# A change to a kernel

A Trainium2 kernel in raw Bass. Each change is traced through the code before it is run; then its result is given, and at the end why.

## The inputs

From the reference program:

~~~python
D_MODEL = 1024
BATCH = 1
SEQ = 256
DEPTH = 1
SSM_WIDTH = D_MODEL // 2
SSM_GROUP = 16
SSM_GROUPS = SSM_WIDTH // SSM_GROUP
SSM_STATE = 64
DT_MIN = 1e-3
DT_MAX = 1e-1
ATTN_HEADS = 8
HEAD_DIM = 64
ATTN_WIDTH = ATTN_HEADS * HEAD_DIM
MOBA_BLOCK = 256
MOBA_TOPK = 3
Q_CHUNK = 64
ROPE_THETA = 500000.0
ROT_DIM = HEAD_DIM // 4
IN_WIDTH = SSM_WIDTH + 3 * ATTN_WIDTH + 2 * D_MODEL
N_EXPERTS = 32
TOP_K = 4
D_FF = D_MODEL
SWIGLU_LIMIT = 7.0
SWIGLU_ALPHA = 1.702
EXPERT_ROWS = 256
RMS_EPS = 1e-5
kernel_name = 'hybrid_s5_moba_moe_block'
_drawn_inputs = setup_inputs
def setup_inputs(seed: int = 0) -> dict:
    key = jax.random.key(seed)
    ks = jax.random.split(key, 32)
    f32 = jnp.float32
    L, D, G, P, C = DEPTH, D_MODEL, SSM_GROUPS, SSM_STATE, SSM_GROUP
    def nrm(k, shape, scale):
        return jax.random.normal(k, shape, f32) * scale
    u01 = jax.random.uniform(ks[8], (L, G), f32)
    return {
        'x': nrm(ks[0], (BATCH, SEQ, D), 1.0),
        'c': nrm(ks[1], (BATCH, D), 1.0),
        'w_ada': nrm(ks[2], (L, D, 6 * D), D ** -0.5),
        'b_ada': nrm(ks[3], (L, 6 * D), 0.01),
        'g_mix': 1.0 + nrm(ks[4], (L, D), 0.01),
        'w_in': nrm(ks[5], (L, D, IN_WIDTH), D ** -0.5),
        'ssm_a_re': -0.5 + nrm(ks[6], (L, G, P), 0.01),
        'ssm_a_im': math.pi * jnp.arange(P, dtype=f32) + nrm(ks[7], (L, G, P), 0.01),
        'ssm_log_dt': math.log(DT_MIN) + u01 * (math.log(DT_MAX) - math.log(DT_MIN)),
        'ssm_b_re': nrm(ks[9], (L, G, P, C), (2 * C) ** -0.5),
        'ssm_b_im': nrm(ks[10], (L, G, P, C), (2 * C) ** -0.5),
        'ssm_c_re': nrm(ks[11], (L, G, C, P), (2 * P) ** -0.5),
        'ssm_c_im': nrm(ks[12], (L, G, C, P), (2 * P) ** -0.5),
        'ssm_d': nrm(ks[13], (L, SSM_WIDTH), 1.0),
        'w_glu': nrm(ks[14], (L, SSM_WIDTH, 2 * D), SSM_WIDTH ** -0.5),
        'w_attn_o': nrm(ks[15], (L, ATTN_WIDTH, D), ATTN_WIDTH ** -0.5),
        'w_out': nrm(ks[16], (L, D, D), D ** -0.5),
        'g_ffn': 1.0 + nrm(ks[17], (L, D), 0.01),
        'w_router': nrm(ks[18], (L, D, N_EXPERTS), D ** -0.5),
        'b_router': nrm(ks[19], (L, N_EXPERTS), 0.01),
        'w_gu': nrm(ks[20], (L, N_EXPERTS, D, 2 * D_FF), D ** -0.5),
        'b_gu': nrm(ks[21], (L, N_EXPERTS, 2 * D_FF), 0.01),
        'w_down': nrm(ks[22], (L, N_EXPERTS, D_FF, D), D_FF ** -0.5),
        'b_down': nrm(ks[23], (L, N_EXPERTS, D), 0.01),
        'g_final': 1.0 + nrm(ks[24], (D,), 0.01),
    }
def setup_inputs(seed=0):
    import zlib
    import numpy as np
    out = dict(_drawn_inputs(seed))
    spreads = {}
    factors = {'g_mix': 6.193,
     'ssm_a_re': 64.0,
     'ssm_log_dt': 20.947,
     'ssm_b_re': 22.472,
     'ssm_b_im': 32.195,
     'ssm_c_re': 25.152,
     'ssm_c_im': 22.018,
     'b_gu': 40.565,
     'b_down': 56.534,
     'g_final': 33.396,
     'ssm_a_im': 5.989,
     'g_ffn': 6.719,
     'b_router': 6.316}
    for name, (base, spread) in spreads.items():
        noise = np.random.default_rng([zlib.crc32(name.encode()), seed]).standard_normal(out[name].shape)
        drawn = base * np.exp(spread * noise) if base else spread * noise
        out[name] = jnp.asarray(drawn.astype(out[name].dtype))
    for name, factor in factors.items():
        out[name] = (out[name] * factor).astype(out[name].dtype)
    return out
~~~

## The kernel

This version passes the check below. Parts that the changes do not touch are left out, as marked.

~~~python
from contextlib import ExitStack
import numpy as np
import concourse.bass as bass
from concourse import mybir
F32 = mybir.dt.float32
I32 = mybir.dt.int32
ALU = mybir.AluOpType
ACT = mybir.ActivationFunctionType
AX = mybir.AxisListType
P = 128
D = 1024
T = 256
TT = T // P
KD = D // P
W = D // 2
KW = W // P
HEADS, HD = 8, 64
G, N, C = 32, 64, 16
ST = G * N // P
EXPERTS, TOPK = 32, 4
CAP = 64
OVER = 15
ITEMS = EXPERTS + OVER
COLS = ITEMS + 1
SLOTS = 12
# ... lines 26 to 28 left out
THETA = 500000.0
HALF = HD // 8
# ... lines 31 to 38 stand in the diff
def constants():
    c = np.zeros((P, C_ALL), np.float32)
    p = np.arange(P)
# ... lines 42 to 44 left out
    turned = (p % HD < 2 * HALF)[:, None]
# ... lines 46 to 53 left out
    past = np.where(p[None, :] <= p[:, None], 0.0, -1e30)
    c[:, C_CAUSAL:C_CAUSAL + P] = past
    c[:, C_CAUSAL + 2 * P:C_CAUSAL + 3 * P] = past
# ... lines 57 to 63 stand in the diff
    c[:, C_MC:C_MC + 2] = (p % (2 * C) // C)[:, None] == np.arange(2)
    return c
def build(nc, x, c, w_ada, b_ada, g_mix, w_in, a_re, a_im, log_dt, b_re, b_im, c_re, c_im, ssm_d,
# ... lines 67 to 69 left out
    def sb(name, shape, dt=F32):
        return ctx.enter_context(nc.sbuf_tensor(name, shape, dt))
# ... lines 72 to 74 left out
    x_tok = sb("x_tok", [P, TT, D])
    xn_tok = sb("xn_tok", [P, TT, D])
    hT = sb("hT", [P, KD, T])
    cst = sb("cst", [P, C_ALL])
    ones = sb("ones", [P, P])
    cols = sb("cols", [P, R_ALL])
    mod = sb("mod", [P, 6 * KD])
# ... lines 82 to 85 left out
    stat = sb("stat", [P, 4, TT])
    ident = cst[:, C_ID:C_ID + P]
    zone = sb("zone", [P, 19456])
    at = [0]
    def cut(n):
        at[0] += n
        assert at[0] <= zone.shape[1]
        return zone[:, at[0] - n:at[0]]
# ... lines 94 to 101 left out
    gbT = cut(KD * T).rearrange("p (m t) -> p m t", m=KD)
    z = cut(4 * 512).rearrange("p (b r n) -> p b r n", b=2, r=2)
# ... lines 104 to 110 stand in the diff
    modrow = [gbT.rearrange("p m t -> p (m t)")[:, 512 * j:512 * j + 512] for j in (1, 2, 3)]
    gluT = ecos.rearrange("p s t -> p (s t)")[:, 0:KW * T].rearrange("p (m t) -> p m t", m=KW)
# ... lines 113 to 125 left out
    sprm = sb("sprm", [P, 5, ST])
    blk = z.rearrange("p b r n -> p (b r n)")
# ... lines 128 to 161 stand in the diff
    arrived = [sem(f"arrived{s}") for s in range(SLOTS)]
    w_used = sem("w_used")
    names = """x_in ident_in const_in rows_in ssm_in bc_in late_in out_stored aside2 aside3 aside6 aside7 aside9
        aside10 aside11 ones_set cols_up cols_sb cond_set ssm_rows sprm_up sprm_sb Bblk_set Cblk0_set
        Cblk1_set BT_up CT0_up CT1_up BT_sb CT0_sb CT1_sb phases modrow_sb modT_up mod1_sb sq1 xn1 xT_up
# ... lines 167 to 176 stand in the diff
        count = [0]
        def link(ins):
            count[0] += 1
            ins.then_inc(s, 1)
            eng.wait_ge(s, count[0])
# ... lines 182 to 214 left out
    PRE = len(order)
# ... lines 216 to 227 left out
    first_behind = [KD + sum(BEHIND.get(m, 0) for m in range(n)) for n in range(16)]
# ... lines 229 to 234 stand in the diff
             9: None,
             10: hT.rearrange("p k t -> p (k t)"), 11: xn_tok.rearrange("p i d -> p (i d)")}
    ring0 = [j for j in range(SLOTS) if j not in aside]
# ... lines 238 to 242 left out
    with nc.Block() as block:
        @block.sync
        def _(sp):
            sp.dma_start(rows[R_C:R_C + KD, :], c.rearrange("a (k p) -> (a k) p", p=P)).then_inc(S["rows_in"], 16)
# ... lines 247 to 251 left out
            for n, src in enumerate(pieces):
                if n >= SLOTS:
                    sp.wait_ge(w_used, n - SLOTS + 1)
                sp.dma_start(slot(n, src.shape[1]), src).then_inc(arrived[n % SLOTS], 16)
                if n == KD:
                    sp.dma_start(cst[:, P:], const[:, P:]).then_inc(S["const_in"], 16)
                    for r, (b, cc) in enumerate(((b_re, c_re), (b_im, c_im))):
                        sp.dma_start(b_in[:, r], b[0].rearrange("(s q) p c -> (q p) s c", q=2)).then_inc(S["bc_in"], 16)
                        sp.dma_start(c_in[:, r], cc[0].rearrange("(m g) c p -> (g c) m p", m=KW)).then_inc(S["bc_in"], 16)
                if n == 3:
                    sp.dma_start(x_tok[:, :, :], x[0].rearrange("(i p) d -> p i d", p=P)).then_inc(S["x_in"], 16)
# ... lines 263 to 269 stand in the diff
                if j == 9:
                    for k, dst in enumerate(halves):
                        sp.dma_start(dst, src[:, k, :]).then_inc(S["aside9"], 16)
                else:
                    sp.dma_start(aside[j].rearrange("p (k n) -> p k n", k=src.shape[1]), src).then_inc(S[f"aside{j}"], 16)
            def ringed(n, e, j):
                src = expert_piece(e, j)
                sp.dma_start(slot(n, src.shape[1]), src).then_inc(arrived[n % SLOTS], 16)
            for n, j in enumerate(ring0):
                sp.wait_ge(w_used, PRE + n - SLOTS + 1)
# ... lines 280 to 292 left out
            sp.wait_ge(S["logit_up"], TT)
            beside(10)
            sp.wait_ge(S["xr_set"], TT)
            beside(11)
            for j in range(SLOTS - RING0, SLOTS):
                sp.wait_ge(w_used, PRE + ring0[j - (SLOTS - RING0)] + 1)
                ringed(PRE + RING0 + j, 1, j)
            def expert_load(item, e):
                for j in range(SLOTS):
                    sp.wait_ge(w_used, item * SLOTS + (PRE + j - SLOTS + 1))
# ... lines 303 to 309 stand in the diff
                    with sp.If(i < count):
                        expert_load(i, sp.value_load(itab[0:1, bass.ds(i, 1)], min_val=0, max_val=EXPERTS - 1))
            for i in range(TT):
                sp.wait_ge(S["fin_out"], i + 1)
                sp.dma_start(out[0, P * i:P * i + P, :], x_tok[:, i, :]).then_inc(S["out_stored"], 16)
            sp.wait_ge(S["out_stored"], 16 * TT)
        @block.tensor
        def _(pe):
            mm = nc.tensor.matmul
            def take(n):
                pe.wait_ge(arrived[n % SLOTS], 16 * (n // SLOTS + 1))
# ... lines 321 to 431 left out
            def scores(h):
# ... lines 433 to 439 left out
                mm(ps[:, 7, P:3 * P], qT[a:a + HD, m, P:T], kT[a:a + HD, m, :], start=True, stop=True,
                   skip_group_check=True).then_inc(S["sc_up"], 1)
            def weigh(h):
# ... lines 443 to 448 left out
                mm(ps[a:a + HD, 7, 0:T], v_tok[:, 0, HD * h:HD * h + HD], probT[:, 0:T], start=True, stop=False,
                   skip_group_check=True)
                mm(ps[a:a + HD, 7, P:T], v_tok[:, 1, HD * h:HD * h + HD], probT[:, T:3 * P], start=False, stop=True,
                   skip_group_check=True).then_inc(S["o_up"], 1)
# ... lines 453 to 475 left out
            for n in range(2):
# ... lines 477 to 482 left out
                last.then_inc(w_used, 1)
                if n == 0:
                    pe.wait_ge(S["bu_read"], KW * 2)
                else:
# ... lines 487 to 494 stand in the diff
                take(place["glu", n])
                w = slot(place["glu", n], 4)
                if n < 2:
                    pe.wait_ge(S["row_sb"], n + 1)
# ... lines 499 to 504 left out
                last.then_inc(w_used, 1)
            def router_columns(i):
                pe.wait_ge(S["xn2"], i + 1)
                pe.wait_ge(S["ya_set"], 2)
                for k in range(KD):
                    last = nc.tensor.transpose(ps[:, 2 * i + k // 4, P * (k % 4):P * (k % 4) + P], xn_tok[:, i, P * k:P * k + P], ident)
# ... lines 511 to 517 stand in the diff
                        a = P * i + CAP * h
                        last = mm(ps[CAP * h:CAP * h + CAP, 4 + i, 0:EXPERTS], hT[:, k, a:a + CAP], wr[:, k, :],
                                  start=(k == 0), stop=(k == KD - 1), skip_group_check=True)
# ... lines 521 to 543 left out
            sel = rt[:, 0]
# ... lines 545 to 548 left out
            for a in (0, CAP):
# ... lines 550 to 557 stand in the diff
                        for c in range(3):
                            last = mm(ps[:, 2, CAP * f:CAP * f + CAP], xpart[:, c, i, P * f:P * f + P], pick[:, i, :],
                                      start=(i == 0 and c == 0), stop=(i == TT - 1 and c == 2), skip_group_check=True)
                last.then_inc(S["hg_up"], 1)
            pe.wait_ge(S["pick_set"], 1)
# ... lines 563 to 604 stand in the diff
                    pe.wait_ge(arrived[slot_of[j]], i * 16 + 16 * round_of[j])
                    return slot(PRE + RING0 + j, k)
                if j in ring0:
                    take(PRE + ring0.index(j))
                    return slot(PRE + ring0.index(j), k)
                pe.wait_ge(S[f"aside{j}"], 32 if j == 9 else 16)
# ... lines 611 to 619 stand in the diff
                    w = item_piece(i, j, first)
                    for b in range(2):
                        for h in range(2):
                            last = mm(ps[CAP * h:CAP * h + CAP, b, :], hg[:, j, :],
# ... lines 624 to 661 stand in the diff
            with pe.Fori(1, EXPERTS) as i:
                item(i)
            with pe.If(count > EXPERTS):
# ... lines 665 to 671 stand in the diff
            link = linker(act, S["lnA"])
# ... lines 673 to 678 left out
            nc.scalar.activation(ldt[:, :], ldt[:, :], ACT.Exp).then_inc(S["dt_set"], 1)
            act.wait_ge(S["lrdt_set"], 1)
            nc.scalar.activation(sprow[:, 0, :], sprow[:, 5, :], ACT.Exp).then_inc(S["mag_set"], 1)
            act.wait_ge(S["angle_set"], 1)
# ... lines 683 to 711 left out
            for g, dst in enumerate((qT, kT, uT, v_tok, gaT[:, 0:4, :], gaT[:, 4:8, :], gbT[:, 0:4, :], gbT[:, 4:8, :])):
# ... lines 713 to 715 left out
                if g == 0:
                    act.wait_ge(S["BT_up"], 1)
                    nc.scalar.copy(BT[:, :, :, :].rearrange("p r m n -> p (r m n)"), ps[:, 6:8, :].rearrange("p b n -> p (b n)")).then_inc(S["BT_sb"], 1)
# ... lines 719 to 726 left out
            act.wait_ge(S["y_skip"], KW)
# ... lines 728 to 736 stand in the diff
                if h == 1:
                    act.wait_ge(S["ya_set"], 1)
                b = 6 - 4 * h
                nc.scalar.activation(sigb, ps[:, b:b + 2, :].rearrange("p b (m t) -> p (b m) t", t=T), ACT.Sigmoid).then_inc(S["sigb_set"], 1)
# ... lines 741 to 749 stand in the diff
                nc.scalar.activation(squares, x_tok[:, i, :], ACT.Square, accum_out=stat[:, 0, i:i + 1]).then_inc(S["sqsum2"], 1)
                act.wait_ge(S["sqsum2"], i + 1)
                nc.scalar.activation(stat[:, 1, i:i + 1], stat[:, 0, i:i + 1], ACT.Sqrt, bias=stat[:, 3, 0:1], scale=1.0 / D).then_inc(S["sq2"], 1)
                act.wait_ge(S["x2T_up"], i + 1)
                for k in range(i * KD // 2, KD):
                    nc.scalar.activation(hT[:, k, P * i:P * i + P], ps[:, 2 * i + k // 4, P * (k % 4):P * (k % 4) + P], ACT.Identity,
                                         bias=mod[:, SH2 + k:SH2 + k + 1], scale=scale2[:, k:k + 1]).then_inc(S["h2_sb"], 1)
                nc.scalar.copy(xpart[:, 0, i], xn_tok[:, i, :]).then_inc(S["xh_set"], 1)
                act.wait_ge(S["xr_set"], i + 1)
                nc.scalar.copy(xpart[:, 1, i], gate_rest[:, i, :]).then_inc(S["xm_set"], 1)
            for i in range(TT):
# ... lines 761 to 782 stand in the diff
            with act.If(count > EXPERTS):
# ... lines 784 to 792 stand in the diff
                nc.scalar.activation(stat[:, 1, i:i + 1], stat[:, 0, i:i + 1], ACT.Sqrt, bias=stat[:, 3, 0:1], scale=1.0 / D).then_inc(S["sq3"], 1)
        @block.gpsimd
        def _(pool):
            nc.gpsimd.memset(ones[:, :], 1.0).then_inc(S["ones_set"], 1)
# ... lines 797 to 806 left out
            for j in range(8):
# ... lines 808 to 820 left out
                link(nc.gpsimd.tensor_tensor(xi, zr, sn, ALU.mult))
# ... lines 822 to 846 stand in the diff
            dve.wait_ge(S["cols_sb"], 1)
            dve.wait_ge(S["cond_half"], 1)
            link(V.tensor_tensor(cond[:, :], cond[:, :], cols[:, R_C:R_C + KD], ALU.mult))
            V.tensor_copy(condb[:, :, :], cond[:, :].unsqueeze(2).to_broadcast([P, KD, 32])).then_inc(S["cond_set"], 1)
            dve.wait_ge(S["dt_set"], 1)
# ... lines 852 to 861 left out
            V.tensor_tensor(two(row(5)), two(are[:, :]), dtb, ALU.mult).then_inc(S["lrdt_set"], 1)
# ... lines 863 to 871 left out
            V.tensor_scalar(row(6), row(6), float(np.float32(3.1415925)), -float(np.float32(3.1415925)), ALU.min, ALU.max).then_inc(S["angle_set"], 1)
# ... lines 873 to 901 left out
            V.scalar_tensor_tensor(scale1[:, :], mod[:, SC1:SC1 + KD], 1.0, cols[:, R_GMIX:R_GMIX + KD], ALU.add, ALU.mult).then_inc(S["scale1_set"], 1)
# ... lines 903 to 928 left out
            def rotary(n):
                dst = (qT, kT)[n]
# ... lines 931 to 954 left out
                V.tensor_tensor(zz[0], br, cs, ALU.mult).then_inc(S["turn"], 1)
                V.tensor_tensor(tz[0], bi, sn, ALU.mult).then_inc(S["turn"], 1)
                V.tensor_tensor(zz[1], bi, cs, ALU.mult).then_inc(S["turn"], 1)
# ... lines 958 to 960 left out
                V.tensor_tensor(zz[0], zz[0], tz[0], ALU.add).then_inc(S["turned"], 1)
                V.tensor_tensor(zz[1], zz[1], tz[1], ALU.subtract).then_inc(S["turned"], 1)
# ... lines 963 to 973 left out
                V.tensor_reduce(mx[:, b, 0:1], prob[:, 0:P], AX.X, ALU.max).then_inc(S["row_max"], 1)
                V.tensor_reduce(mx[:, b, 1:2], prob[:, P:3 * P], AX.X, ALU.max).then_inc(S["row_max"], 1)
# ... lines 976 to 979 left out
                V.tensor_scalar(prob[:, 0:P], prob[:, 0:P], mx[:, b, 2:3], None, ALU.mult).then_inc(S["probs_half"], 1)
# ... lines 981 to 1029 left out
                V.tensor_tensor(mergedT[:, m4, :], mergedT[:, m4, :], ybT[:, m4, :], ALU.add).then_inc(S["merged"], 1)
# ... lines 1031 to 1048 left out
            sel, pos, wgt, ex, eq, run = (rt[:, j] for j in range(6))
# ... lines 1050 to 1069 left out
            slots = cst[:, C_SLOT:C_SLOT + CAP]
            def choose(col):
                for t in range(TT):
                    last = V.tensor_scalar(pick[:, t, :], slots, posI[:, t, bass.ds(col, 1)], None, ALU.is_equal)
                    last.then_inc(S["pick_half" if t == 0 else "pick_set"], 1)
            choose(0)
            for i in range(TT):
                dve.wait_ge(S["ex_set"], i + 1)
                link(V.tensor_tensor(ex[:, i, :], ex[:, i, :], sel[:, i, :], ALU.mult))
# ... lines 1079 to 1086 stand in the diff
            def modulated(done):
                dve.wait_ge(S["hg_up"], done)
                V.tensor_tensor(hg, ps[:, 2, :].rearrange("p (f s) -> p f s", f=KD),
                                scale2[:, :].unsqueeze(2).to_broadcast([P, KD, CAP]), ALU.mult).then_inc(S["hg_half"], 1)
                dve.wait_ge(S["hg_half"], done)
# ... lines 1092 to 1140 stand in the diff
                dve.wait_ge(S["sig_set"], i + 1)
                V.tensor_tensor(gate, gate, sig, ALU.mult).then_inc(S["gate_s"], 1)
# ... lines 1143 to 1150 stand in the diff
                item(i)
            with dve.If(count > EXPERTS):
                with dve.Fori(EXPERTS, ITEMS) as i:
# ... lines 1154 to 1176 stand in the diff
_INS = ["x", "c", "w_ada", "b_ada", "g_mix", "w_in", "ssm_a_re", "ssm_a_im", "ssm_log_dt", "ssm_b_re", "ssm_b_im",
        "ssm_c_re", "ssm_c_im", "ssm_d", "w_glu", "w_attn_o", "w_out", "g_ffn", "w_router", "b_router", "w_gu", "b_gu",
# ... lines 1179 to 1190 left out
~~~

## The check

Each version is built for the chip and then run in the instruction-level simulator with its race detector on. The run must end, and the outputs must be finite and agree with the reference within bounds. A version can fail by a data race, a semaphore race, a deadlock, NaN or inf, wrong values, a read of memory that it has not written, or a refusal by the build. The simulator fills memory that was never written with NaN and refuses most reads of bytes that still belong to an earlier tile.

## Change 1, to the kernel above

~~~diff
--- before.py
+++ after.py
@@ -31,8 +31,8 @@
 TWO_PI = 2.0 * np.pi
 ROUND = 1.5 * 2.0 ** 23
 C_ID, C_COS, C_SIN, C_ROT, C_TRI, C_CAUSAL = 0, 128, 384, 640, 768, 896
-C_SLOT, C_TRI32, C_ID32, C_Q, C_E, C_MB, C_MC = 1280, 1344, 1376, 1408, 1424, 1425, 1427
-C_ALL = 1429
+C_SLOT, C_TRI32, C_ID32, C_Q, C_E, C_MB, C_MC, C_SL = 1280, 1344, 1376, 1408, 1424, 1425, 1427, 1429
+C_ALL = 1430
 BF16 = mybir.dt.bfloat16
 R_C, R_GMIX, R_GFFN, R_ADA, R_D, R_ALL = 0, 8, 16, 24, 72, 76
 SH1, SC1, GT1, SH2, SC2, GT2 = (8 * j for j in range(6))
@@ -57,7 +57,8 @@
     c[:, C_SLOT:C_SLOT + CAP] = np.arange(1, CAP + 1)
     e = np.arange(EXPERTS)
     c[:EXPERTS, C_TRI32:C_TRI32 + EXPERTS] = e[:, None] <= e[None, :]
-    c[:EXPERTS, C_ID32:C_ID32 + EXPERTS] = np.eye(EXPERTS)
+    c[:, C_ID32:C_ID32 + EXPERTS] = (p % EXPERTS)[:, None] == e[None, :]
+    c[:, C_SL] = p % CAP + 1
     c[:, C_Q:C_Q + OVER + 1] = np.arange(OVER + 1)
     c[:EXPERTS, C_E] = e
     c[:, C_MB:C_MB + 2] = (p // N)[:, None] == np.arange(2)
@@ -104,7 +105,7 @@
     BT = cut(2 * KW * P).rearrange("p (r m n) -> p r m n", r=2, m=KW)
     CT = cut(2 * KW * P).rearrange("p (r m n) -> p r m n", r=2, m=KW)
     gates = z.rearrange("p b r n -> p (b r n)")
-    gate_mix, gate_ffn = gates[:, 0:D], gates[:, D:2 * D]
+    gate_mix, gate_ffn = gates[:, 0:D], gates[:, D:D + D // 2]
     xs = sb("xs", [P, 2, 2, 512])
     tmp = sb("tmp", [P, 2, 512])
     ptmp = sb("ptmp", [P, 512])
@@ -128,34 +129,33 @@
     Bblk = blk[:, 0:1024].rearrange("p (r s q c) -> p r s q c", r=2, s=ST, q=2)
     Cblk = blk[:, 1024:2048].rearrange("p (r m q n) -> p r m q n", r=2, m=KW, q=2)
     at[0] = 0
-    acc = cut(TT * D).rearrange("p (i n) -> p i n", i=TT)
+    gate_rest = cut(TT * D).rearrange("p (i n) -> p i n", i=TT)
     hg = cut(KD * CAP).rearrange("p (f s) -> p f s", f=KD)
     gate, up, sig = cut(D // 2), cut(D // 2), cut(D // 2)
     act_ = cut(D // 2)
     actT = cut(D // 2).rearrange("p (j h s) -> p j h s", j=4, h=2)
     ysb = cut(D // 2)
-    pickw = cut(2 * TT * P).rearrange("p (i h n) -> p i h n", i=TT, h=2)
-    pickwT = cut(2 * T).rearrange("p (h t) -> p h t", h=2)
+    poswt = cut(2 * T)
+    pickwT = cut(T)
+    at[0] = 6656
     pick = cut(TT * CAP // 2).bitcast(BF16).rearrange("p (i s) -> p i s", i=TT)
     hotb = cut(CAP)
-    bgu_rows = cut(2 * D)
-    bdn_rows = cut(D)
+    brow = cut(D)
+    rowT = brow[3 * EXPERTS:P, 0:2 * T].rearrange("p (j t) -> p j t", j=2)
     gfin = cut(D)
     xpart = cut(3 * TT * D // 2).bitcast(BF16).rearrange("p (c i d) -> p c i d", c=3, i=TT)
     wr = cut(KD * EXPERTS).rearrange("p (k e) -> p k e", k=KD)
-    rowT = cut(2 * T).rearrange("p (j t) -> p j t", j=2)
     rt = cut(6 * TT * EXPERTS).rearrange("p (j i e) -> p j i e", j=6, i=TT)
     lg = cut(TT * EXPERTS).rearrange("p (i e) -> p i e", i=TT)
     brt = cut(EXPERTS)
     top = cut(TT * 8).rearrange("p (i n) -> p i n", i=TT)
     rs = cut(TT * 4).rearrange("p (i n) -> p i n", i=TT)
-    chunk = cut(8)[0:EXPERTS, :]
+    chunk = cut(8)
     assert at[0] <= 4096 * 2 + 1024 * 5 + 2048
     squares = tmp.rearrange("p r n -> p (r n)")
-    gate_rest = zone[:, 0:TT * D].rearrange("p (i d) -> p i d", i=TT)
     hot = sb("hot", [P, 3, 48])
     posI = sb("posI", [P, TT, COLS])
-    wI = sb("wI", [P, TT, COLS])
+    slotI = sb("slotI", [P, COLS])
     itab = sb("itab", [1, 48], I32)
     icnt = sb("icnt", [1, 2], I32)
     ps = ctx.enter_context(nc.psum_tensor("ps", [P, 8, 512], F32))
@@ -167,10 +167,10 @@
         h_sb proj_sb bu_up bu_read scanned xs_set xs_read rot_up rot_read rope_set sc_up negmax expd probs
         probsT_up probsT_sb o_up o_sb mod2_sb row_up row_sb y_skip gelu sig_ga sig_gb sigb_set ya_set
         yb_used merged out_up x1 sq2 xn2 x2T_up h2_sb logit_up top_set ex_set sel_set pos_up pos_sb pos_half rT_up
-        rT_sb extra_set cum_up hot_set item_up item_sb zeroed hotb_set pick_set hg_up hg_sb gated sig_set
-        act_set y_sb pickw_set pwT_up pwT_sb actT_up actT_sb comb_up comb_add fin sq3 fin_out dt_set mag_set
-        trig_set lrdt_set angle_set phase_lo pick_half pickw_half hg_half up_c gate_s xh_set xr_set xm_set
-        x_split ffn_gated x_but_last scale1_set turn turned row_max probs_half sqsum2 sqsum3 lnD lnA lnP
+        rT_sb extra_set cum_up hot_set item_up item_sb hotb_set pick_set hg_up hg_sb gated sig_set
+        act_set y_sb pw_up pw_sb pwT_set actT_up actT_sb comb_up comb_add sq3 fin_out dt_set mag_set
+        trig_set lrdt_set angle_set phase_lo pick_half slots_set hg_half up_c gate_s xh_set xr_set xm_set
+        x_split scale1_set turn turned row_max probs_half sqsum2 sqsum3 lnD lnA lnP
         cond_half""".split()
     S = {n: sem(n) for n in names}
     def linker(eng, s):
@@ -229,6 +229,7 @@
     ada_behind = [range(first_behind[n], first_behind[n] + BEHIND.get(n, 0)) for n in range(16)]
     MOD_BANK = (5, 6, 7)
     GU_PIECES, DN_PIECES = 8, 4
+    DN_ROWS = (0, 4, 2, 6)
     halves = (gate_mix, tmp.rearrange("p r n -> p (r n)"))
     aside = {2: zone[:, 17408:19456], 3: xs.rearrange("p b r n -> p (b r n)"),
              6: zone[:, 2560:4608], 7: zone[:, 4608:6656],
@@ -263,7 +264,7 @@
             def expert_piece(e, j):
                 if j < GU_PIECES:
                     return w_gu[0, bass.ds(e, 1)].rearrange("e (k p) n -> p (e k) n", p=P)[:, j:j + 1, :]
-                k = 2 * (j - GU_PIECES)
+                k = DN_ROWS[j - GU_PIECES]
                 return w_down[0, bass.ds(e, 1)].rearrange("e (k p) n -> p (e k) n", p=P)[:, k:k + 2, :]
             def beside(j):
                 src = expert_piece(0, j)
@@ -303,7 +304,7 @@
                     ringed(PRE + RING0 + j, e, j)
             with sp.Fori(2, EXPERTS) as i:
                 expert_load(i, i)
-            sp.wait_ge(S["item_sb"], 4)
+            sp.wait_ge(S["item_sb"], 5)
             count = sp.value_load(icnt[0:1, 0:1], min_val=EXPERTS, max_val=ITEMS)
             with sp.If(count > EXPERTS):
                 with sp.Fori(EXPERTS, ITEMS) as i:
@@ -487,8 +488,13 @@
                     pe.wait_ge(S["y_skip"], KW)
                 for k in range(KD):
                     t = (GT1, GT2)[n] + k
-                    last = mm(ps[:, 4 + 2 * n + k // 4, P * (k % 4):P * (k % 4) + P], mod[:, t:t + 1].to_broadcast([P, P]), ident,
-                              start=True, stop=True, skip_group_check=True)
+                    if n == 0:
+                        last = mm(ps[:, 4 + k // 4, P * (k % 4):P * (k % 4) + P], mod[:, t:t + 1].to_broadcast([P, P]), ident,
+                                  start=True, stop=True, skip_group_check=True)
+                    else:
+                        a = CAP * (k // 4)
+                        last = mm(ps[a:a + CAP, 6, P * (k % 4):P * (k % 4) + P], mod[:, t:t + 1].to_broadcast([P, CAP]), ident,
+                                  start=True, stop=True, skip_group_check=True)
                 last.then_inc(S["row_up"], 1)
             pe.wait_ge(S["gelu"], 1)
             for n, b in enumerate((4, 6, 0, 2)):
@@ -511,7 +517,7 @@
                 last.then_inc(S["x2T_up"], 1)
             def router(i):
                 pe.wait_ge(S["x1"], 1)
-                pe.wait_ge(S["late_in"], 80)
+                pe.wait_ge(S["late_in"], 96)
                 pe.wait_ge(S["h2_sb"], KD * (i + 1))
                 for k in range(KD):
                     for h in range(2):
@@ -550,8 +556,11 @@
                 for n, (lhs, src, dst) in enumerate(((tri, 0, 0), (ones, 0, 1), (tri, 1, 1))):
                     mm(ps[a:a + CAP, 7, EXPERTS * dst:EXPERTS * dst + EXPERTS], lhs[:, a:a + CAP], sel[:, src, :],
                        start=(n < 2), stop=(n != 1), skip_group_check=True)
-            mm(ps[0:EXPERTS, 6, 0:1], sel[:, 0, :], ones[:, 0:1], start=True, stop=False, skip_group_check=True)
-            mm(ps[0:EXPERTS, 6, 0:1], sel[:, 1, :], ones[:, 0:1], start=False, stop=True, skip_group_check=True).then_inc(S["pos_up"], 1)
+            for i in range(TT):
+                for a in range(0, P, EXPERTS):
+                    last = mm(ps[a:a + EXPERTS, 6, 0:1], sel[:, i, :], ones[:, 0:1],
+                              start=(i == 0), stop=(i == TT - 1), skip_group_check=True)
+            last.then_inc(S["pos_up"], 1)
             def gather():
                 for f in range(KD):
                     for i in range(TT):
@@ -563,42 +572,48 @@
             pe.wait_ge(S["x_split"], TT)
             gather()
             def further_items():
+                own = slice(3 * EXPERTS, P)
                 pe.wait_ge(S["pos_sb"], 1)
                 for j, src in enumerate((rt[:, 1], rt[:, 2])):
                     for i in range(TT):
-                        last = nc.tensor.transpose(ps[0:EXPERTS, 3, T * j + P * i:T * j + P * i + P], src[:, i, :], ident)
+                        last = mm(ps[own, 3, T * j + P * i:T * j + P * i + P], src[:, i, :], ident, start=True, stop=True,
+                                  skip_group_check=True)
                 last.then_inc(S["rT_up"], 1)
                 pe.wait_ge(S["extra_set"], 1)
-                mm(ps[0:EXPERTS, 6, 1:2], cst[0:EXPERTS, C_TRI32:C_TRI32 + EXPERTS], chunk[:, 3:4], start=True, stop=True,
-                   skip_group_check=True)
-                mm(ps[0:1, 6, 2:3], ones[0:EXPERTS, 0:1], chunk[:, 3:4], start=True, stop=True,
+                for a in range(0, P, EXPERTS):
+                    mm(ps[a:a + EXPERTS, 6, 1:2], cst[0:EXPERTS, C_TRI32:C_TRI32 + EXPERTS], chunk[0:EXPERTS, 3:4], start=True,
+                       stop=True, skip_group_check=True)
+                mm(ps[0:1, 6, 2:3], ones[0:EXPERTS, 0:1], chunk[0:EXPERTS, 3:4], start=True, stop=True,
                    skip_group_check=True).then_inc(S["cum_up"], 1)
                 pe.wait_ge(S["rT_sb"], 1)
                 pe.wait_ge(S["hot_set"], 1)
                 for i in range(TT):
                     for a in (0, CAP):
                         t = P * i + a
-                        mm(ps[a:a + CAP, 4, 16 * i:16 * i + OVER], rowT[:, 0, t:t + CAP], hot[:, 0, EXPERTS:ITEMS], start=True, stop=False,
+                        mm(ps[a:a + CAP, 4, 16 * i:16 * i + OVER], rowT[:, 0, t:t + CAP], hot[own, 0, EXPERTS:ITEMS], start=True, stop=False,
                            skip_group_check=True)
-                        mm(ps[a:a + CAP, 4, 16 * i:16 * i + OVER], ones[:, 0:CAP], hot[:, 1, EXPERTS:ITEMS], start=False, stop=True,
+                        mm(ps[a:a + CAP, 4, 16 * i:16 * i + OVER], ones[own, 0:CAP], hot[own, 1, EXPERTS:ITEMS], start=False, stop=True,
                            skip_group_check=True)
-                        mm(ps[a:a + CAP, 5, 16 * i:16 * i + OVER], rowT[:, 1, t:t + CAP], hot[:, 0, EXPERTS:ITEMS], start=True, stop=True,
-                           skip_group_check=True)
+                mm(ps[:, 5, 0:OVER], ones[own, :], hot[own, 1, EXPERTS:ITEMS], start=True, stop=True, skip_group_check=True)
                 mm(ps[0:1, 6, 8:8 + ITEMS], cst[:, C_E:C_E + 1], hot[:, 0, 0:ITEMS], start=True, stop=True,
                    skip_group_check=True).then_inc(S["item_up"], 1)
-            def combine_weights(i):
-                pe.wait_ge(S["pickw_set"], i)
-                for t in range(TT):
-                    for h in range(2):
-                        last = nc.tensor.transpose(ps[:, 5, T * h + P * t:T * h + P * t + P], pickw[:, t, h, :], ident)
-                last.then_inc(S["pwT_up"], 1)
+            def positions(i, first):
+                if first:
+                    pe.wait_ge(S["item_sb"], 5)
+                else:
+                    pe.wait_ge(S["pw_sb"], i)
+                for h in range(2):
+                    last = mm(ps[CAP * h:CAP * h + CAP, 5, :], hotb[3 * EXPERTS:P, :], brow[3 * EXPERTS:P, 0:2 * T],
+                              start=True, stop=True, skip_group_check=True)
+                last.then_inc(S["pw_up"], 1)
             def combine(i, t):
                 if t == 0:
                     pe.wait_ge(S["y_sb"], i)
-                    pe.wait_ge(S["pwT_sb"], i)
+                    pe.wait_ge(S["pwT_set"], i)
                 for h in range(2):
                     pe.wait_ge(S["comb_add"], i * 4 + max(2 * t + h - 1, 0))
-                    mm(ps[:, 6 + h, :], pickwT[:, h, P * t:P * t + P], ysb, start=True, stop=True).then_inc(S["comb_up"], 1)
+                    half = slice(CAP * h, CAP * h + CAP)
+                    mm(ps[:, 6 + h, :], pickwT[half, P * t:P * t + P], ysb[half, :], start=True, stop=True).then_inc(S["comb_up"], 1)
             def item_piece(i, j, first):
                 k = 1 if j < GU_PIECES else 2
                 if not first:
@@ -611,9 +626,10 @@
                 return None if j == 9 else aside[j].rearrange("p (k n) -> p k n", k=k)
             def item(i, first=False):
                 pe.wait_ge(S["hotb_set"], i + 1)
-                for b in range(2):
-                    for h in range(2):
-                        mm(ps[CAP * h:CAP * h + CAP, b, :], hotb, bgu_rows[:, D * b + 512 * h:D * b + 512 * h + 512],
+                for h in range(2):
+                    for b in range(2):
+                        own = slice(EXPERTS * b, EXPERTS * b + EXPERTS)
+                        mm(ps[CAP * h:CAP * h + CAP, b, :], hotb[own, :], brow[own, 512 * h:512 * h + 512],
                            start=True, stop=False, skip_group_check=True)
                 pe.wait_ge(S["hg_sb"], i + 1)
                 for j in range(GU_PIECES):
@@ -624,38 +640,41 @@
                                       w[:, 0, D * b + 512 * h:D * b + 512 * h + 512],
                                       start=False, stop=(j == GU_PIECES - 1), skip_group_check=True)
                     last.then_inc(w_used, 1)
-                    if j == 1 and not first:
-                        combine_weights(i)
-                    if j == 3 and first:
-                        further_items()
-                    if j in (3, 4) and not first:
-                        combine(i, j - 3)
+                    if j == 3:
+                        if first:
+                            further_items()
+                        else:
+                            combine(i, 0)
+                if not first:
+                    combine(i, 1)
                 pe.wait_ge(S["pick_set"], i + 2)
                 gather()
                 if first:
                     pe.wait_ge(S["rT_sb"], 1)
                 else:
                     pe.wait_ge(S["y_sb"], i)
+                own = slice(2 * EXPERTS, 3 * EXPERTS)
                 for h in range(2):
-                    last = mm(ps[CAP * h:CAP * h + CAP, 3, :], hotb, bdn_rows[:, 512 * h:512 * h + 512],
+                    last = mm(ps[CAP * h:CAP * h + CAP, 3, :], hotb[own, :], brow[own, 512 * h:512 * h + 512],
                               start=True, stop=False, skip_group_check=True)
                 if first:
                     last.then_inc(S["comb_up"], 2 * TT)
+                positions(i, first)
                 pe.wait_ge(S["act_set"], i + 1)
-                if first:
-                    pe.wait_ge(S["item_sb"], 4)
                 for j in range(4):
                     last = nc.tensor.transpose(ps[:, 4, P * j:P * j + P], act_[:, P * j:P * j + P], ident)
-                last.then_inc(S["actT_up"], 1)
-                pe.wait_ge(S["actT_sb"], i + 1)
+                    if j % 2 == 1:
+                        last.then_inc(S["actT_up"], 1)
                 for j in range(DN_PIECES):
+                    if j % 2 == 0:
+                        pe.wait_ge(S["actT_sb"], i * 2 + (j // 2 + 1))
                     w = item_piece(i, GU_PIECES + j, first)
                     for kk in range(2):
-                        k = 2 * j + kk
+                        k = DN_ROWS[j] + kk
                         wk = halves[kk] if w is None else w[:, kk, :]
                         for h in range(2):
                             last = mm(ps[CAP * h:CAP * h + CAP, 3, :], actT[:, k % 4, k // 4, :], wk[:, 512 * h:512 * h + 512],
-                                      start=False, stop=(k == KD - 1), skip_group_check=True)
+                                      start=False, stop=(j == DN_PIECES - 1 and kk == 1), skip_group_check=True)
                     last.then_inc(w_used, 1)
             item(0, first=True)
             count = pe.value_load(icnt[0:1, 0:1], min_val=EXPERTS, max_val=ITEMS)
@@ -665,7 +684,6 @@
                 with pe.Fori(EXPERTS, ITEMS) as i:
                     with pe.If(i < count):
                         item(i)
-            combine_weights(count)
             combine(count, 0), combine(count, 1)
         @block.scalar
         def _(act):
@@ -728,9 +746,10 @@
             nc.scalar.activation(gluT, uT, ACT.Gelu_apprx_tanh).then_inc(S["gelu"], 1)
             act.wait_ge(S["proj_sb"], 8)
             nc.scalar.activation(gbT, gbT, ACT.Sigmoid).then_inc(S["sig_gb"], 1)
-            for j, dst in enumerate((gate_mix, gate_ffn)):
-                act.wait_ge(S["row_up"], j + 1)
-                nc.scalar.copy(dst[:, :], ps[:, 4 + 2 * j:6 + 2 * j, :].rearrange("p b n -> p (b n)")).then_inc(S["row_sb"], 1)
+            act.wait_ge(S["row_up"], 1)
+            nc.scalar.copy(gate_mix, ps[:, 4:6, :].rearrange("p b n -> p (b n)")).then_inc(S["row_sb"], 1)
+            act.wait_ge(S["row_up"], 2)
+            nc.scalar.copy(gate_ffn, ps[:, 6, :]).then_inc(S["row_sb"], 1)
             nc.scalar.activation(gaT, gaT, ACT.Sigmoid).then_inc(S["sig_ga"], 1)
             for h in range(2):
                 act.wait_ge(w_used, place["glu", 2 * h + 1] + 1)
@@ -741,9 +760,9 @@
             act.wait_ge(S["merged"], 2)
             act.dma_start(wr[:, :, :], w_router[0].rearrange("(k p) e -> p k e", p=P)).then_inc(S["late_in"], 16)
             act.dma_start(brt[:, :], b_router.to_broadcast([P, EXPERTS])).then_inc(S["late_in"], 16)
-            act.wait_ge(S["zeroed"], 1)
-            act.dma_start(bgu_rows[0:EXPERTS, :], b_gu[0]).then_inc(S["late_in"], 16)
-            act.dma_start(bdn_rows[0:EXPERTS, :], b_down[0]).then_inc(S["late_in"], 16)
+            for j in range(2):
+                act.dma_start(brow[EXPERTS * j:EXPERTS * j + EXPERTS, :], b_gu[0, :, D * j:D * j + D]).then_inc(S["late_in"], 16)
+            act.dma_start(brow[2 * EXPERTS:3 * EXPERTS, :], b_down[0]).then_inc(S["late_in"], 16)
             act.dma_start(gfin, g_final.rearrange("(a d) -> a d", a=1).to_broadcast([P, D])).then_inc(S["late_in"], 16)
             for i in range(TT):
                 act.wait_ge(S["x1"], i + 1)
@@ -761,22 +780,20 @@
                 act.wait_ge(S["top_set"], i + 1)
                 nc.scalar.activation(rt[:, 3, i, :], lg[:, i, :], ACT.Exp, bias=rs[:, i, 0:1]).then_inc(S["ex_set"], 1)
             act.wait_ge(S["rT_up"], 1)
-            act.wait_ge(S["zeroed"], 1)
-            nc.scalar.copy(rowT[0:EXPERTS, :, :].rearrange("p j t -> p (j t)"), ps[0:EXPERTS, 3, :]).then_inc(S["rT_sb"], 1)
-            def combine_copies(i):
-                act.wait_ge(S["pwT_up"], i + 1)
-                nc.scalar.copy(pickwT.rearrange("p h t -> p (h t)"), ps[:, 5, :]).then_inc(S["pwT_sb"], 1)
+            nc.scalar.copy(brow[3 * EXPERTS:P, 0:2 * T], ps[3 * EXPERTS:P, 3, :]).then_inc(S["rT_sb"], 1)
             def item(i, first=False):
-                if not first:
-                    combine_copies(i)
                 act.wait_ge(S["gated"], i + 1)
                 nc.scalar.activation(sig, gate, ACT.Sigmoid, scale=ALPHA).then_inc(S["sig_set"], 1)
-                act.wait_ge(S["actT_up"], i + 1)
-                nc.scalar.copy(actT.rearrange("p j h s -> p (j h s)"), ps[:, 4, :]).then_inc(S["actT_sb"], 1)
-                act.wait_ge(w_used, i * SLOTS + (PRE + SLOTS))
-                nc.scalar.copy(ysb, ps[:, 3, :]).then_inc(S["y_sb"], 1)
+                for j in range(2):
+                    act.wait_ge(S["actT_up"], i * 2 + (j + 1))
+                    nc.scalar.copy(actT[:, 2 * j:2 * j + 2].rearrange("p j h s -> p (j h s)"),
+                                   ps[:, 4, T * j:T * j + T]).then_inc(S["actT_sb"], 1)
+                act.wait_ge(S["pw_up"], i + 1)
+                if not first:
+                    act.wait_ge(S["pwT_set"], i)
+                nc.scalar.copy(poswt, ps[:, 5, :]).then_inc(S["pw_sb"], 1)
             item(0, first=True)
-            act.wait_ge(S["item_sb"], 4)
+            act.wait_ge(S["item_sb"], 5)
             count = act.value_load(icnt[0:1, 0:1], min_val=EXPERTS, max_val=ITEMS)
             with act.Fori(1, EXPERTS) as i:
                 item(i)
@@ -784,9 +801,10 @@
                 with act.Fori(EXPERTS, ITEMS) as i:
                     with act.If(i < count):
                         item(i)
-            combine_copies(count)
-            for i in range(TT):
-                act.wait_ge(S["fin"], 2 * i + 2)
+            nc.scalar.activation(stat[:, 1, :], stat[:, 3, :], ACT.Sqrt).then_inc(S["sq3"], 1)
+            act.wait_ge(S["sq3"], 1)
+            for i in range(TT):
+                act.wait_ge(S["comb_add"], count * 4 + (2 * i + 2))
                 nc.scalar.activation(xn_tok[:, i, :], x_tok[:, i, :], ACT.Square,
                                      accum_out=stat[:, 0, i:i + 1]).then_inc(S["sqsum3"], 1)
                 act.wait_ge(S["sqsum3"], i + 1)
@@ -822,25 +840,18 @@
                 link(nc.gpsimd.tensor_tensor(t, zi, cs, ALU.mult))
                 nc.gpsimd.tensor_tensor(xi, xi, t, ALU.add).then_inc(S["xs_set"], 1)
                 pool.wait_ge(S["xs_set"], j + 1)
-            pool.wait_ge(S["merged"], 2)
-            for dst in (bgu_rows, bdn_rows):
-                link(nc.gpsimd.memset(dst, 0.0))
-            nc.gpsimd.memset(rowT, 0.0).then_inc(S["zeroed"], 1)
             for i in range(TT):
                 pool.wait_ge(S["xh_set"], i + 1)
                 nc.gpsimd.tensor_tensor(gate_rest[:, i, :], xn_tok[:, i, :], xpart[:, 0, i], ALU.subtract).then_inc(S["xr_set"], 1)
                 pool.wait_ge(S["xm_set"], i + 1)
                 nc.gpsimd.tensor_tensor(xpart[:, 2, i], gate_rest[:, i, :], xpart[:, 1, i], ALU.subtract).then_inc(S["x_split"], 1)
                 pool.wait_ge(S["x_split"], i + 1)
-            nc.gpsimd.memset(acc, 0.0).then_inc(S["comb_add"], 2 * TT)
-            pool.wait_ge(w_used, PRE + GU_PIECES)
-            nc.gpsimd.memset(pickw, 0.0).then_inc(S["pwT_up"], 1)
         @block.vector
         def _(dve):
             link = linker(dve, S["lnD"])
             V = nc.vector
             link(V.memset(stat[:, 3, :], EPS))
-            for table in (hot, posI, wI):
+            for table in (hot, posI):
                 link(V.memset(table[:, :, :], 0.0))
             dve.wait_ge(S["cols_up"], 1)
             V.tensor_copy(cols[:, :], ps[:, 7, 0:R_ALL]).then_inc(S["cols_sb"], 1)
@@ -1079,8 +1090,7 @@
                 link(V.tensor_reduce(rs[:, i, 2:3], ex[:, i, :], AX.X, ALU.add))
                 link(V.reciprocal(rs[:, i, 2:3], rs[:, i, 2:3]))
                 link(V.tensor_scalar(wgt[:, i, :], ex[:, i, :], rs[:, i, 2:3], None, ALU.mult))
-                link(V.tensor_copy(wI[:, i, 0:EXPERTS], wgt[:, i, :]))
-            V.tensor_copy(hot[0:EXPERTS, 0, 0:EXPERTS], cst[0:EXPERTS, C_ID32:C_ID32 + EXPERTS]).then_inc(S["pos_sb"], 1)
+            V.tensor_copy(hot[:, 0, 0:EXPERTS], cst[:, C_ID32:C_ID32 + EXPERTS]).then_inc(S["pos_sb"], 1)
             dve.wait_ge(S["pos_sb"], 1)
             def expert_of(i):
                 V.tensor_copy(hotb, hot[:, 0, bass.ds(i, 1)].to_broadcast([P, CAP])).then_inc(S["hotb_set"], 1)
@@ -1092,49 +1102,49 @@
                 V.tensor_tensor(hg, hg, mod[:, SH2:SH2 + KD].unsqueeze(2).to_broadcast([P, KD, CAP]), ALU.add).then_inc(S["hg_sb"], 1)
             expert_of(0)
             modulated(1)
-            link(V.tensor_copy(chunk[:, 0:1], ps[0:EXPERTS, 6, 0:1]))
+            link(V.tensor_copy(chunk[:, 0:1], ps[:, 6, 0:1]))
             link(V.tensor_scalar(chunk[:, 1:2], chunk[:, 0:1], float(CAP), None, ALU.is_gt))
             link(V.tensor_scalar(chunk[:, 2:3], chunk[:, 0:1], float(2 * CAP), chunk[:, 1:2], ALU.is_gt, ALU.add))
             V.tensor_scalar(chunk[:, 3:4], chunk[:, 0:1], float(3 * CAP), chunk[:, 2:3], ALU.is_gt, ALU.add).then_inc(S["extra_set"], 1)
             dve.wait_ge(S["extra_set"], 1)
             dve.wait_ge(S["cum_up"], 1)
-            link(V.tensor_copy(chunk[:, 4:5], ps[0:EXPERTS, 6, 1:2]))
+            link(V.tensor_copy(chunk[:, 4:5], ps[:, 6, 1:2]))
             link(V.tensor_tensor(chunk[:, 5:6], chunk[:, 4:5], chunk[:, 3:4], ALU.subtract))
-            iq = cst[0:EXPERTS, C_Q:C_Q + OVER]
-            oh, base, hs = (hot[0:EXPERTS, j, EXPERTS:ITEMS] for j in range(3))
+            iq = cst[:, C_Q:C_Q + OVER]
+            oh, base, hs = (hot[:, j, EXPERTS:ITEMS] for j in range(3))
             link(V.tensor_scalar(oh, iq, chunk[:, 5:6], None, ALU.is_ge))
             link(V.tensor_scalar(hs, iq, chunk[:, 4:5], None, ALU.is_lt))
             link(V.tensor_tensor(oh, oh, hs, ALU.mult))
             link(V.tensor_scalar(base, iq, chunk[:, 5:6], 1.0, ALU.subtract, ALU.add))
             V.scalar_tensor_tensor(base, base, -float(CAP), oh, ALU.mult, ALU.mult).then_inc(S["hot_set"], 1)
             dve.wait_ge(S["item_up"], 1)
-            link(V.tensor_copy(posI[:, :, EXPERTS:ITEMS], ps[:, 4, 0:TT * 16].rearrange("p (i n) -> p i n", i=TT)[:, :, 0:OVER]))
-            V.tensor_copy(wI[:, :, EXPERTS:ITEMS], ps[:, 5, 0:TT * 16].rearrange("p (i n) -> p i n", i=TT)[:, :, 0:OVER]).then_inc(S["item_sb"], 2)
+            V.tensor_copy(posI[:, :, EXPERTS:ITEMS], ps[:, 4, 0:TT * 16].rearrange("p (i n) -> p i n", i=TT)[:, :, 0:OVER]).then_inc(S["item_sb"], 1)
+            V.tensor_copy(slotI[:, 0:EXPERTS], cst[:, C_SL:C_SL + 1].to_broadcast([P, EXPERTS])).then_inc(S["item_sb"], 1)
+            V.tensor_scalar(slotI[:, EXPERTS:ITEMS], ps[:, 5, 0:OVER], -1.0, cst[:, C_SL:C_SL + 1], ALU.mult, ALU.add).then_inc(S["item_sb"], 1)
             V.tensor_copy(itab[:, 0:ITEMS], ps[0:1, 6, 8:8 + ITEMS]).then_inc(S["item_sb"], 1)
             V.tensor_scalar(icnt[:, 0:1], ps[0:1, 6, 2:3], float(EXPERTS), None, ALU.add).then_inc(S["item_sb"], 1)
-            dve.wait_ge(S["item_sb"], 4)
+            dve.wait_ge(S["item_sb"], 5)
             count = dve.value_load(icnt[0:1, 0:1], min_val=EXPERTS, max_val=ITEMS)
             def weights_of(col, i):
-                dve.wait_ge(S["pwT_up"], i)
-                for t in range(TT):
-                    for h in range(2):
-                        last = V.tensor_scalar(pickw[:, t, h, CAP * h:CAP * h + CAP], slots, posI[:, t, bass.ds(col, 1)],
-                                               wI[:, t, bass.ds(col, 1)], ALU.is_equal, ALU.mult)
-                        last.then_inc(S["pickw_set" if t + h == 2 else "pickw_half"], 1)
-            def add_item(i):
-                for t in range(TT):
-                    for h in range(2):
-                        dve.wait_ge(S["comb_up"], i * 4 + (2 * t + h + 1))
-                        if t + h == 0:
-                            dve.wait_ge(S["comb_add"], i * 4)
-                        V.tensor_tensor(acc[:, t, 512 * h:512 * h + 512], acc[:, t, 512 * h:512 * h + 512], ps[:, 6 + h, :],
-                                        ALU.add).then_inc(S["comb_add"], 1)
+                dve.wait_ge(S["pw_sb"], i)
+                V.scalar_tensor_tensor(pickwT, poswt[:, 0:T], slotI[:, bass.ds(col, 1)], poswt[:, T:2 * T],
+                                       ALU.is_equal, ALU.mult).then_inc(S["pwT_set"], 1)
+            def scaled_rows(i):
+                dve.wait_ge(w_used, i * SLOTS + PRE)
+                V.tensor_tensor(ysb, ps[:, 3, :], gate_ffn, ALU.mult).then_inc(S["y_sb"], 1)
+            def add_rows(i, t):
+                for h in range(2):
+                    dve.wait_ge(S["comb_up"], i * 4 + (2 * t + h + 1))
+                    V.tensor_tensor(x_tok[:, t, 512 * h:512 * h + 512], x_tok[:, t, 512 * h:512 * h + 512], ps[:, 6 + h, :],
+                                    ALU.add).then_inc(S["comb_add"], 1)
             def item(i, first=False):
                 dve.wait_ge(S["hg_up"], i + 1)
                 choose(i + 1)
                 if not first:
                     weights_of(i - 1, i)
-                    add_item(i)
+                    scaled_rows(i)
+                    dve.wait_ge(S["comb_add"], i * 4)
+                    add_rows(i, 0)
                 dve.wait_ge(w_used, i * SLOTS + (PRE + GU_PIECES))
                 V.tensor_scalar(gate, ps[:, 0, :], LIMIT, None, ALU.min).then_inc(S["gated"], 1)
                 V.tensor_scalar(up, ps[:, 1, :], LIMIT, -LIMIT, ALU.min, ALU.max).then_inc(S["up_c"], 1)
@@ -1143,8 +1153,12 @@
                 dve.wait_ge(S["gate_s"], i + 1)
                 dve.wait_ge(S["up_c"], i + 1)
                 V.scalar_tensor_tensor(act_, up, 1.0, gate, ALU.add, ALU.mult).then_inc(S["act_set"], 1)
+                if first:
+                    dve.engine_nop().then_inc(S["comb_add"], 2 * TT)
+                else:
+                    add_rows(i, 1)
                 modulated(i + 2)
-                dve.wait_ge(S["actT_up"], i + 1)
+                dve.wait_ge(S["actT_up"], i * 2 + 2)
                 expert_of(i + 1)
             item(0, first=True)
             with dve.Fori(1, EXPERTS) as i:
@@ -1154,23 +1168,11 @@
                     with dve.If(i < count):
                         item(i)
             weights_of(count - 1, count)
+            scaled_rows(count)
             dve.wait_ge(S["comb_add"], count * 4)
-            for t in range(TT):
-                V.tensor_tensor(acc[:, t, :], acc[:, t, :], gate_ffn[:, :], ALU.mult).then_inc(S["ffn_gated"], 1)
-            for t in range(TT):
-                dve.wait_ge(S["ffn_gated"], t + 1)
-                V.tensor_tensor(x_tok[:, t, :], x_tok[:, t, :], acc[:, t, :], ALU.add).then_inc(S["x_but_last"], 1)
-            dve.wait_ge(S["x_but_last"], TT)
-            for t in range(TT):
-                for h in range(2):
-                    n = 2 * t + h
-                    c = slice(512 * h, 512 * h + 512)
-                    dve.wait_ge(S["comb_up"], count * 4 + (n + 1))
-                    V.tensor_tensor(acc[:, t, c], ps[:, 6 + h, :], gate_ffn[:, c], ALU.mult).then_inc(S["comb_add"], 1)
-                    dve.wait_ge(S["comb_add"], count * 4 + (n + 1))
-                    V.tensor_tensor(x_tok[:, t, c], x_tok[:, t, c], acc[:, t, c], ALU.add).then_inc(S["fin"], 1)
-            for i in range(TT):
-                dve.wait_ge(S["sq3"], i + 1)
+            add_rows(count, 0), add_rows(count, 1)
+            for i in range(TT):
+                dve.wait_ge(S["sq3"], i + 2)
                 link(V.reciprocal(stat[:, 2, i:i + 1], stat[:, 1, i:i + 1]))
                 V.scalar_tensor_tensor(x_tok[:, i, :], x_tok[:, i, :], stat[:, 2, i:i + 1], gfin, ALU.mult, ALU.mult).then_inc(S["fin_out"], 1)
     ctx.close()
~~~

### Trace

1. Hunks in order.
 - Constants: C_SL column added, C_ID32 tiled over 128 partitions.
 - `gate_ffn` shrinks to 512 columns.
 - Zone: `acc`, `pickw` and the bias tables give way to `poswt`, `pickwT` [P,256] and `brow`; outside the zone, `wI` gives way to `slotI`.
 - Semaphores: pw_up, pw_sb and pwT_set in; zeroed, fin and others out.
 - Sync: DN_ROWS piece order, item_sb 5.
 - PE: gate rows in bank 6, late_in 96, four-quadrant counts in bank 6, `further_items` on partitions 96-127, `positions` in bank 5, K=64 `combine`, split actT_up.
 - ACT: gate copies, three bias DMAs, half copies from bank 4, `poswt` copy, extra sq3.
 - Pool: memsets removed.
 - DVE: replicated `chunk`, `slotI`, one-op weights, scaled `ysb`, accumulation into `x_tok`.

2. Zone sums, in fp32 words. `gate_rest` is 0:2048, `hg` to 2560, gate/up/sig/`act_` to 4608, `actT` to 5120, `ysb` to 5632, `poswt` to 6144, `pickwT` to 6400. After `at[0] = 6656`: `pick` to 6720, `hotb` to 6784, `brow` to 7808, `gfin` to 8832, `xpart` to 11904, `wr` to 12160, `rt` to 12544. The rest ends well below the asserted 15360. The DMAs into `wr`, `brow` and `gfin` follow `act.wait_ge(S["merged"], 2)`. Whether the out projection still reads bytes at 11904 depends on where `mergedT` lies, and that line is left out.

3. Do `poswt` and `pickwT` overwrite aside 7 (4608:6656) too early? `poswt` is written after pw_up, which PE issues behind piece 7's matmuls, and matmuls complete in program order. `pickwT` follows pw_sb. `ysb` follows `w_used` at 12i+PRE. All are late enough.

4. Late loads: wr, brt, two b_gu halves, b_down and gfin make 6*16 = 96, equal to `pe.wait_ge(S["late_in"], 96)`. `brow` rows 0-95 come from DMA. Rows 96-127, columns 0:512, come from ACT's rT_sb copy, and nothing reads columns 512:1024 there. The removed memsets therefore expose no unwritten read.

5. Gate row: `a = CAP * (k // 4)` puts output columns 0:512 on partitions 0-63 and 512:1024 on 64-127, the layout bank 3 has through `ps[CAP * h:CAP * h + CAP, 3, :]`. Scaling `ysb` by `gate_ffn` before combining is algebraically equal. The next user of banks 6-7 waits for row_sb 2.

6. Counts: for each 32-partition quadrant, i=0 starts and i=1 accumulates. The Trainium skill's PSUM page gives has_written per quadrant and column, so a start in another quadrant clears nothing here. `chunk` is then the same in every quadrant, and the cumulative matmul repeats at a=0, 32, 64, 96. `ones[own, ...]` sums only 32 rows, so the replication is not counted four times. C_E stays zero above row 31, so `itab` is right.

7. Weights: bank 5 receives the expert's positions and weights on all partitions through `hotb[3 * EXPERTS:P, :]`. For item 5, `slotI` is p%64+1. For an extra item, base is -64c and `slotI` is p%64+1+64c. `is_equal` and then `mult` give the right weight. `combine` uses K=64 halves into banks 6 and 7, so its different row tiles use different banks.

8. Bias matmuls: row tile 0-31 writes bank 0 and 32-63 writes bank 1; b_down uses 64-95 into bank 3. No two distinct partial row tiles share a bank there. The later K=128 streams use all the rows.

9. Item 0 counters: comb_up gets 4 from the b_down matmul and comb_add gets 4 from `engine_nop`. In item 1, `combine(1,0)` needs comb_add 4, y_sb 1 and pwT_set 1. DVE supplies the latter two after pw_sb 1 and w_used 12+PRE, both from item 0. `add_rows(1,0)` takes comb_up 5 and 6. `combine(1,1)` needs comb_add 5 and 6, already given. `add_rows(1,1)` brings it to 8, which item 2 waits for.
 The same holds at i=31. The tail `weights_of(count-1, count)` matches PE's final `combine`. No cycle appears.

10. Overwrites: `hotb` changes after actT_up 2i+2, behind its last readers on PE. `poswt` waits for pwT_set i, bank 5 for pw_sb i, and bank 3 for y_sb i. In item 0, bank 4's `posI` read is closed by item_sb 5 inside `positions`, ahead of the transposes.

11. Down projection: pieces cover k = 0,1 / 4,5 / 2,3 / 6,7, and k%4 is 0,1 for the first two. `actT_sb` at 2i+1 admits those and 2i+2 admits the others. The stop flag falls on the last piece. The values are complete.

12. What separates the split transposes from the split copies? PE runs `nc.tensor.transpose(ps[:, 4, P * j:P * j + P], ...)` for j=0..3, with `if j % 2 == 1: last.then_inc(S["actT_up"], 1)`. In item 0, j=1 raises actT_up to 1. ACT, on `act.wait_ge(S["actT_up"], i * 2 + (j + 1))` with j=0, then reads `ps[:, 4, 0:256]` on all 128 partitions. PE goes straight on to j=2 and j=3, writing columns 256:512 of bank 4 on all partitions.
 PE's first actT_sb wait comes after both transposes. Nothing orders the ACT read against these writes.

13. Are disjoint columns enough? No. The Trainium skill's PSUM page says a TensorE write and a ScalarE read in one bank and quadrant collide even when their columns are disjoint. It asks for guarding by bank × quadrant rather than by address. The removed version raised actT_up once, after j=3, which closed this. The new pair is open in every item: at i=1 the values are 3 and 4, and at i=31 they are 63 and 64.

14. Could an earlier ACT wait hide it? ACT's preceding instruction is the sigmoid for sig_set, on which act_set and hence the transposes depend. ACT is therefore already waiting when actT_up steps, and the overlap is likely as well as unordered.

15. The tail: sq3 is raised once early, so `i + 2` matches. ACT squares `x_tok` after comb_add count*4+2 and +4, which cover each tile's two additions. `fin_out` follows sq3, so this closes.

16. Weighing: arithmetic, counters and space come out consistent, leaving only the unseen place of `mergedT` open. The one fault established is the unordered PE write and ACT read of bank 4, met first in item 0. The forecast is a PSUM bank conflict; the remaining doubt is whether the detector compares banks or only bytes.

Verdict before the run: it fails with a data race (chance of passing: 35 in 100).

### Result

The version failed with a data race.

~~~text
PsumBankConflict: PSUM bank conflict (core 0): Activation READ(ps) and the earlier PE WRITE(ps) both use PSUM bank 4, partitions 0-31, and nothing orders them: the earlier instruction is PE instruction #879 and engine Activation is only synchronized with PE instructions through #877.
Prior Instruction I-1499 :  PE Matmult out=[dt.float32@ps_set+2432:[[4096, 128], [1, 128]]] in=[dt.float32@cst_set:[[1430, 128], [1, 128]], dt.float32@zone_set+4480:[[19456, 128], [1, 128]]] start_tensor_calc=True stop_tensor_calc=True is_transpose=True tile_size=(128, 128) tile_position=(0, 0)  update:S[actT_up]++1
Current Instruction I-2059 : ACT TensorCopy wait:S[actT_up]>=1 out=[dt.float32@zone_set+4608:[[19456, 128], [1, 256]]] in=[dt.float32@ps_set+2048:[[4096, 128], [1, 256]]]  update:S[actT_sb]++1
~~~

## Trying a fix

Steps 12 and 13 found this. The message's PE #879 is the j=3 transpose (column 384, `act_` at 4096+384); Activation, released by `actT_up` 1, knows PE only through #877, j=1. Moving j=2 and j=3 to bank 0, idle after `act_set`, keeps the split.

~~~diff
--- before.py
+++ after.py
@@ -663,5 +663,5 @@
                 pe.wait_ge(S["act_set"], i + 1)
                 for j in range(4):
-                    last = nc.tensor.transpose(ps[:, 4, P * j:P * j + P], act_[:, P * j:P * j + P], ident)
+                    last = nc.tensor.transpose(ps[:, 4 - 4 * (j // 2), P * j:P * j + P], act_[:, P * j:P * j + P], ident)
                     if j % 2 == 1:
                         last.then_inc(S["actT_up"], 1)
@@ -788,5 +788,5 @@
                     act.wait_ge(S["actT_up"], i * 2 + (j + 1))
                     nc.scalar.copy(actT[:, 2 * j:2 * j + 2].rearrange("p j h s -> p (j h s)"),
-                                   ps[:, 4, T * j:T * j + T]).then_inc(S["actT_sb"], 1)
+                                   ps[:, 4 - 4 * j, T * j:T * j + T]).then_inc(S["actT_sb"], 1)
                 act.wait_ge(S["pw_up"], i + 1)
                 if not first:
~~~

The first copy reads bank 4 while PE writes bank 0. `act_set` follows DVE's bank 0 read through `gated`, `sig_set` and `gate_s`. PE takes `actT_sb` 2i+2 before the next item's bias matmuls overwrite bank 0, and DVE's next read follows them through `w_used`. No count or space changes. What remains is a fault hidden in item 1 or the tail; the counters there recount correctly, so passing is likely. Chance of passing: 84 in 100.

The patched version passed the check.

The run confirms that the patched version has no unordered pair left that the check reports; it was not run on a chip. The patch cures the fault: the first copy reads bank 4 while the later transposes write bank 0. It keeps the split and the chance of overlap. A PE wait for `actT_sb` at 2i+1 before j=2 would likewise order the pair, but gives that overlap up.

## Why change 1 failed

The deciding rule comes from the Trainium skill's PSUM page: different engines must be kept apart by bank and quadrant, not by address.

A chip could be harmed too, if the two accesses overlap in time. The same page reports `PSUM_COLLISION` and mostly wrong read data for a TensorE write beside a ScalarE read, even at disjoint columns. That was not run for this kernel.

The trace in hindsight. The forecast was right, and for the right cause. Steps 12 and 13 decided it and hold: the first sets `actT_up` after j=1 against the missing PE wait before j=2 and j=3, the second supplies the bank × quadrant rule.

The message settles step 16's doubt: the detector compares banks and partitions, not only bytes. Step 2 left the place of `mergedT` open because its line is left out. The patched version keeps that zone layout and passed, so the simulator found no fault there. Step 14's view of the timing was likely, not shown.

To carry over. When one semaphore increment after several TensorE writes to a PSUM bank is split so that ScalarE or VectorE can read early, check that the remaining writes go to another bank or quadrant, or wait for the read. Disjoint columns do not suffice.
